# A change to a kernel

A Trainium2 kernel in Tile. Each change is traced through the code before it is run; then its result is given, and at the end why.

## The inputs

From the reference program:

~~~python
D_MODEL = 1024
BATCH = 1
SEQ = 512
DEPTH = 2
CTX_LEN = 256
GRID_W = 64
N_EVEN = (DEPTH + 1) // 2
N_ODD = DEPTH // 2
EPS = 1e-6
RET_HEADS = 4
RET_HEAD_DIM = D_MODEL // 8
RET_W = RET_HEADS * RET_HEAD_DIM
RET_CHUNK = 128
ROPE_BASE = 10000.0
ROPE_PAIRS = (RET_HEAD_DIM // 8, 3 * RET_HEAD_DIM // 16, 3 * RET_HEAD_DIM // 16)
CONV_CH = D_MODEL // 2
CONV_K = 31
EVEN_IN = 4 * RET_W + 2 * CONV_CH
EVEN_MIX = RET_W + CONV_CH
POOL_CH = D_MODEL // 2
POOL_WINDOWS = (2, 4, 8, 16)
POOL_GROUPS = len(POOL_WINDOWS)
POOL_GC = POOL_CH // POOL_GROUPS
SG_CH = D_MODEL // 2
SG_GROUPS = 4
SG_GC = SG_CH // SG_GROUPS
SG_CHUNK = 128
ODD_IN = POOL_CH + 2 * SG_CH
ODD_MIX = POOL_CH + SG_CH
D_FF = ((8 * D_MODEL // 3 + 255) // 256) * 256
kernel_name = 'hybrid_retention_conformer_pool_gmlp_prefix_dit'
_first_inputs = setup_inputs
_narrow_inputs = setup_inputs
~~~

The reference program's inputs, by name, type and shape:

~~~text
x: float32 [1, 512, 1024]
c: float32 [1, 1024]
ctx: float32 [1, 256, 1024]
c_ctx: float32 [1024]
ada_w: float32 [2, 1024, 6144]
ada_b: float32 [2, 6144]
norm_w: float32 [2, 2, 1024]
even_w_in: float32 [1, 1024, 3072]
even_w_out: float32 [1, 1024, 1024]
ret_decay_logit: float32 [1, 2, 4]
conv_dw_w: float32 [1, 31, 512]
conv_ln_w: float32 [1, 512]
conv_ln_b: float32 [1, 512]
odd_w_in: float32 [1, 1024, 1536]
odd_w_out: float32 [1, 1024, 1024]
pool_w: float32 [1, 4, 128, 128]
pool_scale: float32 [1, 512]
sg_ln_w: float32 [1, 512]
sg_ln_b: float32 [1, 512]
sg_w: float32 [1, 4, 128, 128]
sg_b: float32 [1, 4, 128]
ffn_w_gate: float32 [2, 1024, 2816]
ffn_w_up: float32 [2, 1024, 2816]
ffn_w_down: float32 [2, 2816, 1024]
final_norm_w: float32 [1024]
~~~

## The kernel

This version passes the check below. Parts that the changes do not touch are left out, as marked.

~~~python
from contextlib import ExitStack
import numpy as np
import concourse.bass as bass
import concourse.tile as tile
from concourse import mybir
from concourse._compat import with_exitstack
F32 = mybir.dt.float32
F32R = mybir.dt.float32r
BF16 = mybir.dt.bfloat16
AF = mybir.ActivationFunctionType
ALU = mybir.AluOpType
P = 128
D = 1024
KD = 8
T = 512
C = 256
NH = 4
CONV_K = 31
DFF = 2816
EPS = 1e-6
WINDOWS = (2, 4, 8, 16)
GRID_W = 64
# ... lines 23 to 29 stand in the diff
Q_AT = (5, 6, 6, 7)
Q_REST = (0.1, 0.1, 0.2, 0.2)
G_AT = (12.0, 17.0, 22.0, 27.0)
CTX_AT = (30.0, 34.0) + tuple(43.0 + 1.8 * i for i in range(8))
CSS_AT = 26.0
LW_AT = 42.0
# ... lines 36 to 40 left out
AR_BUFS = 3
ADA_AHEAD = 6
PUT_DMA = range(4, 8)
WAYS = ((19, None), (20, "slots"), (21, "slots"), (22, "f"), (23, None))
R0_AT = 4.0
PREP_D = ((0, 1), (0, 4), (1, 4))
N0 = 5
# ... lines 48 to 54 stand in the diff
PREPARED = 3
AT_ONCE = 4
LATE = 2
SIDE = 5
SIDE_FIRST = 1
SIDE_EACH = 2
# ... lines 61 to 70 stand in the diff
V_FIN = 128
V_CLW = 136
V_CLB = 140
V_PSC = 144
V_CW = 148
V_N = 272
K_ID = 0
K_EDGE = 128
K_LW = 154
# ... lines 80 to 86 left out
        lo = np.clip(t - left, 0, T - 1)
        hi = np.clip(t + right, 0, T - 1)
# ... lines 89 to 91 left out
def shape_constants():
# ... lines 93 to 106 left out
    def angles(ps, pr, pc):
        parts = []
        for q, n in zip((ps, pr, pc), PAIRS):
            freq = np.float32(10000.0) ** (-np.arange(n, dtype=np.float32) / np.float32(n))
            parts.append(q[:, None].astype(np.float32) * freq[None, :].astype(np.float32))
        return np.concatenate(parts, -1).astype(np.float32)
# ... lines 113 to 124 left out
class Plan:
    INTO = {"PE": 0.29, "DVE": 0.13, "ACT": 0.13, "POOL": 0.2, "DMA": 1.4}
    def __init__(self):
# ... lines 128 to 130 left out
        self.filler = []
        self.lead = 0.3
        self.table = None
        self.before = {}
    def begin(self):
# ... lines 136 to 140 left out
        self.read = {}
        self.begun = set()
        self.pending = set()
        self.table = None
    def keys(self, ap):
        o = ap.offset % 1024
        return [(ap.name, b) for b in range(o // 128, (o + max(1, ap.free_size()) - 1) // 128 + 1)]
    def ready(self, *aps):
        return max((self.written.get(k, 0.0) for a in aps for k in self.keys(a)), default=0.0)
    def start(self, eng, ins, out=None):
        r = self.ready(*ins)
        if out is not None:
            r = max(r, self.read.get(self.before.get(out.name), 0.0))
        return max(self.free[eng], r + self.INTO[eng] if r else 0.0)
    def run(self, eng, us, ins, out):
# ... lines 156 to 163 left out
        end = at + us
        self.free[eng] = end
        for k in self.keys(out):
            self.written[k] = end
        self.begun.add(out.name)
# ... lines 169 to 172 left out
        self.agenda.sort(key=lambda e: e[0])
# ... lines 174 to 209 left out
def trunk_kernel(ctx: ExitStack, tc: tile.TileContext, A, out: bass.AP):
    nc = tc.nc
    const = ctx.enter_context(tc.tile_pool(name="const", bufs=1))
    xres = ctx.enter_context(tc.tile_pool(name="xres", bufs=1))
    wraw = ctx.enter_context(tc.tile_pool(name="wraw", bufs=4))
    whl = ctx.enter_context(tc.tile_pool(name="whl", bufs=5))
# ... lines 216 to 218 left out
    banks = {"g": list(range(8))}
    held = [None] * 8
    cnt = [0]
    def nm(s):
        cnt[0] += 1
        return f"{s}{cnt[0]}"
    def slot(dt=F32, cols=T):
        return act.tile([P, cols], dt, name=nm("a"), tag="act")
# ... lines 227 to 230 left out
        plan.before[t.name], held[b] = held[b], t.name
        return t
    def by_use(bs):
        return sorted(bs, key=lambda b: plan.read.get(held[b], 1e9 if held[b] in plan.begun else 0.0))
# ... lines 235 to 241 left out
    gate = []
    def noted(op, fixed=0.06):
        def f(**kw):
            latest[0] = op(**kw).ins
            us = fixed + kw["in0"].free_size() / 945
            dve[0] += us
            plan.run("DVE", us, [v for n, v in kw.items() if hasattr(v, "free_size") and n != "out"], kw["out"])
        return f
    def pooled(op):
        def f(**kw):
            op(**kw)
            us = 0.35 if "in0" in kw and "in1" not in kw else 0.3 + 0.165 * kw["out"].free_size()
            plan.run("POOL", us, [v for n, v in kw.items() if hasattr(v, "free_size") and n != "out"], kw["out"])
        return f
    def ACT(**kw):
        last_act[0] = nc.scalar.activation(**kw).ins
        table = kw["func"] if kw["func"] in (AF.Exp, AF.Silu, AF.Gelu, AF.Sigmoid) else None
        more = [kw[n] for n in ("scale", "bias") if hasattr(kw.get(n), "free_size")]
        us = 0.1 + kw["in_"].free_size() / 1200 + 0.09 * len(more) + (1.3 if table and table != plan.table else 0.0)
        if plan.on:
            plan.table = table or plan.table
        plan.run("ACT", us, [kw["in_"]] + more, kw["out"])
# ... lines 264 to 270 left out
        nc.tensor.matmul(ps, L, R, start=start, stop=stop)
        plan.run("PE", us, (L, R), ps)
    def add_dma(out, in_):
        nc.gpsimd.dma_start(out=out, in_=in_, accum_op=ALU.add)
        if plan.on:
            plan.free["POOL"] = plan.start("POOL", (out, in_)) + 1.04
        plan.run("DMA", 0.1 + 4.2 * in_.free_size() / 1024, (out, in_), out)
    TT = noted(nc.vector.tensor_tensor)
# ... lines 279 to 282 left out
    vec = const.tile([P, V_N], F32, name="vec")
# ... lines 284 to 302 left out
    cbx = const.tile([P, D], F32, name="cbx")
    filler = []
    pace = {"rate": 0.0, "due": 0.0, "place": False, "lead": LEAD}
    def place(piece):
# ... lines 307 to 314 left out
    def tick(us):
# ... lines 316 to 324 left out
        elif filler:
            pace["due"] += us * pace["rate"]
            while filler and pace["due"] >= filler[0][0]:
                cost, piece = filler.pop(0)
# ... lines 329 to 334 left out
        agenda.sort(key=lambda e: e[0])
# ... lines 336 to 338 left out
    def drain(keep=0):
        while len(filler) > keep:
            place(filler.pop(0)[1])
    def low_part(lo, src, hi, name):
        def steps():
            by_dma = name in DL
# ... lines 345 to 358 left out
    def split_w(raw, cols, name, pool=None):
        hi = (pool or whl).tile([P, 1024], F32R, name=nm("wh"), tag="wh")
        lo = (pool or whl).tile([P, 1024], F32R, name=nm("wl"), tag="wl")
# ... lines 362 to 364 left out
    def load_w(w, k0, kn, c0, cn, name=None):
        per = 1024 // cn
        res = []
        with tc.high_priority(offset=AHEAD):
            for a in range(0, kn, per):
                n = min(kn - a, per)
                raw = wraw.tile([P, 1024], F32, name=nm("raw"), tag="raw")
                r0 = (k0 + a) * P
                nc.sync.dma_start(out=raw[:, :n * cn].rearrange("p (k c) -> p k c", c=cn),
                                  in_=w[r0:r0 + n * P, c0:c0 + cn].rearrange("(k p) c -> p k c", p=P))
                with ExitStack() as behind:
                    for ins in gate:
                        behind.enter_context(tc.issue_after(ins))
                    hi, lo = split_w(raw[:, :n * cn], n * cn, name)
                for k in range(n):
                    s = slice(k * cn, (k + 1) * cn)
                    res.append((hi[:, s], lo[:, s]))
        return res
    extra = [None]
    def feeder(order):
        raw = []
        W = {o[3]: [] for o in order}
        todo = list(order)
        def fetch():
            if len(raw) < len(order):
                w, r0, c0 = order[len(raw)][:3]
                r = wraw.tile([P, 1024], F32, name=nm("raw"), tag="raw")
# ... lines 392 to 409 left out
        MM(ps, L, R, start=first, stop=last)
        tick(4 * R.shape[1] / 2400)
    def split(src, cols=T, name=None):
        hi = slot(F32R)
        lo = slot(F32R)
        ACT(out=hi[:, :cols], in_=src, func=AF.Copy)
        low_part(lo[:, :cols], src, hi[:, :cols], name)
        return hi[:, :cols], lo[:, :cols]
    def mm3(ps, L, R, first, last):
        (lh, ll), (rh, rl) = L, R
        MM(ps, lh, rl, start=first, stop=False)
        MM(ps, lh, rh, start=False, stop=False)
        MM(ps, ll, rh, start=False, stop=last)
# ... lines 423 to 425 left out
    def paired(tiles, operands, after=lambda k: None):
# ... lines 427 to 434 left out
    def gemm(w, kn, c0, ntile, rhs, evac, k0=0, name=None):
        cn = ntile * P
        per = 1024 // cn
        ps = [bank() for _ in range(ntile)]
        for ka in range(0, kn, per):
            kb = min(kn, ka + per)
            W = load_w(w, k0 + ka, kb - ka, c0, cn, name)
            for i in range(ntile):
                for k in range(ka, kb):
                    hi, lo = W[k - ka]
                    s = slice(i * P, (i + 1) * P)
                    mm3(ps[i], (hi[:, s], lo[:, s]), rhs[k], k == 0, k == kn - 1)
        for i in range(ntile):
            evac(i, ps[i])
    def gemm_acc(w, k0, kn, rhs, gate, name=None):
        for half in range(2):
            def ev(i, ps):
                d = half * 4 + i
                STT(out=xT[d], in0=ps, scalar=gate[:, d:d + 1], in1=xT[d], op0=ALU.mult, op1=ALU.add)
            gemm(w, kn, half * 512, 4, rhs, ev, k0, name)
    def rstd_diag(ss, mean_scale):
        n = ss.shape[1]
        nt = n // P
# ... lines 458 to 481 left out
        TT(out=sums[1], in0=sums[0], in1=sums[1], op=ALU.add)
        return sums[1]
    def norm_half(c, sums, scales, h, ready):
# ... lines 485 to 488 left out
        nt = n // P
# ... lines 490 to 493 left out
        TS(out=v, in0=p4[:, :nt], scalar1=1.0 / D, scalar2=EPS, op0=ALU.mult, op1=ALU.add)
# ... lines 495 to 497 left out
        a, s = scales()
# ... lines 499 to 505 left out
        def sub():
            k, kw = late.pop(0)
            STT(**kw)
            ready.append(k)
        for k in range(KD):
# ... lines 511 to 516 left out
            late.append((k, dict(out=lo, in0=t, scalar=s[:, k:k + 1], in1=hi.bitcast(F32),
                                 op0=ALU.add, op1=ALU.subtract)))
# ... lines 519 to 524 left out
        gate[:] = latest[0], last_act[0]
    def residuals(last, finish, prep=(), at_once=AT_ONCE, end=False):
# ... lines 527 to 529 left out
        def residual(d, i, ps, put, sums):
# ... lines 531 to 533 left out
            if end and (i, d) == (1, KD - 1):
# ... lines 535 to 543 left out
            if switch[0]:
                ACT(out=first, in_=q[:, :4], func=switch.pop())
                switch.append(None)
            if end and (i, d) == (1, KD - 2):
# ... lines 548 to 552 left out
            if sums:
                TT(out=q, in0=sums.pop(), in1=q, op=ALU.add)
# ... lines 555 to 558 left out
        for i, c in enumerate(HALVES):
            sums = []
            d = 0
            while d < KD:
                m = at_once if i == d == 0 else 1
                for j, (ps, put) in enumerate(last(range(d, d + m), c)):
                    plan.spawn(residual(d + j, i, ps, put, sums))
                    for _ in range(prep.count((i, d + j))):
# ... lines 567 to 570 left out
    def bridge(last, scales, head, prepare, prep, at_once=AT_ONCE):
        h = [(slot(F32R), slot(F32R)) for _ in range(KD)]
        ready = [[], []]
        prepare_next[0] = prepare
        residuals(last, lambda i, sums: norm_half(HALVES[i], sums, scales, h, ready[i]), prep, at_once)
        for i, c in enumerate(HALVES):
            for k in head(c, h):
                plan.until(lambda: k in ready[i])
        return h
    def put_of(d, ps, c, gate):
        return lambda: STT(out=xT[d][:, c], in0=ps, scalar=gate[:, d:d + 1], in1=xT[d][:, c],
                           op0=ALU.mult, op1=ALU.add)
    def last_of(W, rhs, gate):
        def last(ds, c):
            ps = [bank()[:, :256] for _ in ds]
            for k in range(4):
                for d, p in zip(ds, ps):
# ... lines 588 to 595 stand in the diff
            fetch()
        for _ in range(PREPARED):
            prepare()
        with tc.manual_schedule(engines=by_hand):
            banks.update(g=list(range(7)), m=[7])
            plan.begin()
            switch[0] = func
            h = bridge(last_of(W, rhs, gate), scales, lambda c, h: head(V, c, h), prepare, prep)
            end()
            plan.on = False
        banks.update(g=list(range(BANKS_G)), m=list(range(BANKS_G, 8)))
        return h
    def gate_half(W, sg):
        def head(c, h):
            ps = [bank() for _ in range(4)]
            late = LATE if c.start else 0
            for k in range(KD):
                yield k
                for i in range(4):
                    for j in range(k + 1) if i == 3 and k == late else (k,) if i < 3 or k > late else ():
                        mm3(ps[i][:, :256], cols_of(W[j], i), (h[j][0][:, c], h[j][1][:, c]), j == 0, j == KD - 1)
            for i in range(4):
                ACT(out=sg[i][:, c], in_=ps[i][:, :256], func=AF.Silu)
        return head
    def scale_vec(scale, l, i):
        a = const.tile([P, KD], F32, name=nm("av"))
        o = V_NORM + (2 * l + i) * 8
        STT(out=a, in0=scale, scalar=1.0, in1=vec[:, o:o + 8], op0=ALU.add, op1=ALU.mult)
        return a
    mods = {}
    araw = [None]
    def row_dot(raw, row, dst, last=True):
        STT(out=raw if last else dump, in0=raw, scalar=1.0, in1=row, op0=ALU.mult, op1=ALU.mult, accum_out=dst)
    def ada(l, m):
        acc = const.tile([P, KD], F32, name=nm("acc"))
        md = const.tile([P, KD], F32, name=nm("mod"))
        mods[(l, m)] = md
        def piece(d):
            def f():
                raw = araw[0].tile([P, D], F32, name=nm("ar"), tag="ar", bufs=AR_BUFS)
                r0 = m * D + d * P
                nc.sync.dma_start(out=raw, in_=A["ada_wT"][l, r0:r0 + P, :])
                row_dot(raw, cbx, acc[:, d:d + 1])
                if d == KD - 1:
                    o = V_ADAB + 48 * l + 8 * m
# ... lines 641 to 646 stand in the diff
        todo = [(m, d) for m in which for d in range(KD)]
        for m in which:
            mods[(0, m)] = const.tile([P, KD], F32, name=nm("mod"))
        def load():
            if len(raws) == len(todo):
                return
            m, d = todo[len(raws)]
            w = A["ada_wT"][0, m * D + d * P:m * D + (d + 1) * P, :]
            if len(raws) < n_ar:
                raw = araw[0].tile([P, D], F32, name=nm("ar"), tag="ar", bufs=AR_BUFS)
                nc.sync.dma_start(out=raw, in_=w)
                raws[(m, d)] = raw[:, :T], raw[:, T:]
            else:
                raws[(m, d)] = slot(), slot()
                for i, raw in enumerate(raws[(m, d)]):
                    nc.sync.dma_start(out=raw, in_=w[:, i * T:(i + 1) * T])
        def piece(m, d, i):
            def f():
                row_dot(raws[(m, d)][i], cbx[:, i * T:(i + 1) * T], accs[m][:, d, i:i + 1])
                if i:
                    load()
                if i and d == KD - 1:
                    acc = accs[m]
                    TT(out=mods[(0, m)], in0=acc[:, :, 0], in1=acc[:, :, 1], op=ALU.add)
                    o = V_ADAB + 8 * m
                    TT(out=mods[(0, m)], in0=mods[(0, m)], in1=vec[:, o:o + 8], op=ALU.add)
            return f
        return load, [(0.65, piece(m, d, i)) for m, d in todo for i in range(2)]
    def even_start(pool):
        w_in = A["even_w_in"]
        def load_ada(k):
            raws = []
            for m in range(2):
                if k < HOLD:
                    raw = pool.tile([P, D], F32, name=nm("ar"), tag="ar", bufs=START_BUFS)
                else:
                    raw = whl.tile([P, D], F32, name=nm("ar"), tag=("wh", "wl")[m])
                r0 = m * D + k * P
                nc.sync.dma_start(out=raw, in_=A["ada_wT"][0, r0:r0 + P, :])
                raws.append(raw)
            return raws
        crow = []
        for i in range(2):
            cr = pool.tile([P, D], F32, name=nm("ar"), tag="ar", bufs=START_BUFS)
            nc.gpsimd.dma_start(out=cr[0:1, :], in_=A["c2"][i:i + 1, :])
# ... lines 692 to 694 left out
        def load_wr(k):
            wr = wraw.tile([P, D], F32, name=nm("raw"), tag="raw")
            nc.sync.dma_start(out=wr, in_=w_in[k * P:(k + 1) * P, 2048:3072])
            wrs.append(wr)
        cacc = const.tile([P, 2, KD], F32, name="cacc")
        acol = const.tile([P, KD], F32, name="acol")
        xacc = const.tile([P, 2, KD], F32, name="xacc")
        adab = vec[:, V_ADAB:V_ADAB + 16].rearrange("p (m d) -> p m d", m=2)
        cbc = pool.tile([P, D], F32, name="cbc")
        hx = []
        def warm(n, rhs):
            ps = bank()
            for _ in range(n):
                MM(ps[:, :256], ones, rhs[:, :256], start=True, stop=True)
        def c_rows(i, cb):
            for j in range(2):
                s = slice(j * T, (j + 1) * T)
                ps = bank()
                MM(ps, ones[0:1, :], crow[i][0:1, s], start=True, stop=True)
                yield lambda s=s, ps=ps: ACT(out=cb[:, s], in_=ps, func=AF.Silu)
        def dots(k, m):
            row_dot(raws[k][m], cbx, xacc[:, m, k:k + 1], last=False)
        def cols(k):
            TT(out=xacc[:, :, k:k + 1], in0=xacc[:, :, k:k + 1], in1=adab[:, :, k:k + 1], op=ALU.add)
            STT(out=acol[:, k:k + 1], in0=xacc[:, 1, k:k + 1], scalar=1.0, in1=vec[:, V_NORM + k:V_NORM + k + 1],
                op0=ALU.add, op1=ALU.mult)
        def hi_of(src):
            hi = slot(F32R)
            ACT(out=hi, in_=src, func=AF.Copy)
            return hi
        def lo_of(src, hi):
            lo = slot(F32R)
            TT(out=lo, in0=src, in1=hi.bitcast(F32), op=ALU.subtract)
            return lo
        def ctx_dot(k, m):
            row_dot(raws[k][m], cbc, cacc[:, m, k:k + 1])
        Wq = []
        q_raw = []
        def q_load():
            wr = wraw.tile([P, 1024], F32, name=nm("raw"), tag="raw")
# ... lines 735 to 738 left out
        def q_split():
            n = len(Wq)
            Wq.append(split(q_raw[n // 2][:, n % 2 * T:(n % 2 + 1) * T], name='q'))
        raws.append(load_ada(0))
        nc.sync.dma_start(out=vec, in_=A["vec"])
        load_wr(0)
        lg = const.tile([P, 8], F32, name="lg")
        z1 = sm(8, "z1")
        TS(out=z1, in0=lgz, scalar1=-1.0, scalar2=None, op0=ALU.mult)
        TT(out=z1, in0=z1, in1=lgz, op=ALU.min)
# ... lines 749 to 751 left out
        for k in range(KD):
# ... lines 753 to 778 left out
            if k == 4:
                rows = list(c_rows(0, cbx))
        for f in rows:
            f()
        TT(out=sums[1], in0=sums[0], in1=sums[1], op=ALU.add)
# ... lines 784 to 791 left out
        rows = list(c_rows(1, cbc))
# ... lines 793 to 806 left out
        ps = [bank() for _ in range(8)]
        ps = ps[4:] + ps[:4]
        for k in range(KD):
# ... lines 810 to 813 left out
            else:
                W = [(wh[0], lo_of(wrs[k][:, :T], wh[0]))]
# ... lines 816 to 824 left out
            if k:
                W = [(wh[0], lo_of(wrs[k][:, :T], wh[0]))]
# ... lines 827 to 857 left out
        for _ in range(N0):
# ... lines 859 to 869 left out
    def even_mix(dpool, hx, us, ctx_cols, cacc, lg, nlg, Wq):
        araw[0] = dpool
# ... lines 872 to 876 left out
        order = [(w_in, 2 * b * P, c0, name, name) for c0, name in ((1536, "g"), (512, "k"), (1024, "v")) for b in range(4)]
# ... lines 878 to 882 left out
        W, fetch, prepare = feeder(order)
        for _ in range(2):
# ... lines 885 to 896 left out
        def tap(i, n):
            def f():
                j = order_j[n]
                wcol = cwc[:, i * CONV_K + j:i * CONV_K + j + 1]
                o, src = span(j)
                if n == 0:
                    cv[i] = slot()
                    ACT(out=cv[i], in_=us[i], func=AF.Copy, scale=wcol)
                else:
                    STT(out=cv[i][:, o], in0=us[i][:, src], scalar=wcol, in1=cv[i][:, o], op0=ALU.mult, op1=ALU.add)
# ... lines 907 to 930 left out
        for n, piece in enumerate(late):
            taps.insert(LATE_STEP * n, piece)
        for n, piece in enumerate(ada(0, 2)):
# ... lines 934 to 964 left out
        for i, ps in paired(range(NH), lambda i, k: (cols_of(Wq[k], i), hx[k])):
            Q.append(rope(ps, T, rope_x[0], rope_x[1]))
        sg = []
# ... lines 968 to 971 left out
        ps = [bank() for _ in range(4)]
# ... lines 973 to 982 left out
        def state_decay():
            for lt in range(2):
                for d in range(2):
                    k0 = K_LW + 2 * lt + d
# ... lines 987 to 992 left out
        for i, ps in paired(range(NH), lambda i, k: (cols_of(W["k"][k], i), hx[k])):
            kx.append(rope(ps, T, rope_x[0], rope_x[1]))
        kc = []
        for j, ps in paired(range(2), lambda j, k: (cols_of(hc[k], j), W["k"][k]), lambda k: k < KD - 1 and after(k)):
# ... lines 997 to 1008 left out
        for j, ps in paired(range(2), lambda j, k: (cols_of(hc[k], j), W["v"][k])):
# ... lines 1010 to 1057 left out
        for j, ps in paired(range(4), lambda j, k: (cols_of(hx[k], j), W["v"][k]), freed):
# ... lines 1059 to 1161 left out
        def side_taps(n):
            for _ in range(min(n, len(side))):
                j = side.pop(0)
                o, src = span(j)
# ... lines 1166 to 1172 left out
        plan.filler = filler
        plan.begin()
        filler.append((0.0, lambda: plan.spawn(conv_norm())))
        load, dots = ada_ahead((3, 4), 3)
        for _ in range(ADA_AHEAD):
# ... lines 1178 to 1212 left out
        banks.update(g=by_use(range(5)), m=by_use([5, 6, 7])[::-1])
        ps = [bank() for _ in range(4)]
# ... lines 1215 to 1237 left out
        banks.update(g=by_use(range(7)), m=[7])
        a = []
        def scales():
            if not a:
                drain()
                a.append(scale_vec(mods[(0, 4)], 0, 1))
            return a[0], mods[(0, 3)]
        sg4 = [slot() for _ in range(4)]
        h = bridge(last, scales, gate_half(W["f"], sg4), prepare, PREP_D, 1)
        plan.on = False
        return h, sg4
    def v_half(V, c, h):
        tiles = range(c.start // P, c.stop // P)
        ps = [bank() for _ in tiles]
        v_banks.extend(ps)
        for k in range(KD):
            yield k
            for j, p in zip(tiles, ps):
                s = slice(j * P, (j + 1) * P)
# ... lines 1257 to 1259 left out
    def v_end():
        for ps in v_banks:
            v = slot()
            ACT(out=v, in_=ps, func=AF.Gelu)
            vn.append(v)
    def odd_layer(dpool, hx):
        w_in = A["odd_w_in"]
        bcr = [dpool.tile([P, T], F32, name=f"bc{i}") for i in range(3)]
        for i in range(3):
            nc.scalar.dma_start(out=bcr[i], in_=A["rows"][i:i + 1, :].partition_broadcast(P))
        sgw = dpool.tile([P, T], F32, name="sgw")
        nc.scalar.dma_start(out=sgw, in_=A["sg_wT"])
        plw = dpool.tile([P, T], F32, name="plw")
        nc.scalar.dma_start(out=plw.rearrange("p (g d) -> p g d", g=4),
                            in_=A["pool_w"].rearrange("g c d -> c g d"))
        for v in vn:
# ... lines 1276 to 1283 left out
            TS(out=v, in0=v, scalar1=mv[:, 0:1], scalar2=r[:, 0:1], op0=ALU.subtract, op1=ALU.mult)
# ... lines 1285 to 1287 left out
        pw = split(plw)
        pooled = []
        def ev_p(i, ps):
# ... lines 1291 to 1294 left out
            t = dpool.tile([P, n], F32, name=nm("pp"), tag="pp", bufs=2)
            nc.vector.memset(t[:, 0:PAD], 0.0)
            nc.vector.memset(t[:, PAD + T:], 0.0)
            ACT(out=t[:, PAD:PAD + T], in_=ps, func=AF.Copy)
            cur, span, ln = t, 1, n
            while span < w:
                nx = dpool.tile([P, n], F32, name=nm("pq"), tag="pq", bufs=2)
# ... lines 1302 to 1306 left out
            STT(out=m, in0=cur[:, o:o + T], scalar=1.0 / w, in1=t[:, PAD:PAD + T], op0=ALU.mult, op1=ALU.subtract)
            ko = K_EDGE + sum(x - 1 for x in WINDOWS[:i])
            for a0, n0, kk in ((0, left, ko), (T - right, right, ko + left)):
                if n0:
                    TT(out=m[:, a0:a0 + n0], in0=cur[:, o + a0:o + a0 + n0], in1=kst[:, kk:kk + n0], op=ALU.mult)
                    TT(out=m[:, a0:a0 + n0], in0=m[:, a0:a0 + n0], in1=t[:, PAD + a0:PAD + a0 + n0],
                       op=ALU.subtract)
            pooled.append(split(m))
        gemm(w_in, KD, 0, 4, hx, ev_p, name='op')
        u = []
        def ev_u(i, ps):
            t = slot()
            ACT(out=t, in_=ps, func=AF.Gelu)
            u.append(t)
        gemm(w_in, KD, 512, 4, hx, ev_u, name='ou')
        pool_cat = []
        for g in range(4):
            s = slice(g * P, (g + 1) * P)
# ... lines 1325 to 1327 left out
            ACT(out=t, in_=ps, func=AF.Copy, scale=vec[:, V_PSC + g:V_PSC + g + 1])
            pool_cat.append(split(t))
        sg_cat = []
        for g in range(4):
            ps = bank()
            for n in range(4):
                nc.tensor.matmul(ps[:, n * P:(n + 1) * P], vn[n][:, g * P:(g + 1) * P],
                                 sgw[:, g * P:(g + 1) * P], start=True, stop=True)
            t = slot()
            TT(out=t.rearrange("p (n q) -> p n q", n=4), in0=ps.rearrange("p (n q) -> p n q", n=4),
               in1=bcr[2][:, g * P:(g + 1) * P].unsqueeze(1).broadcast_to([P, 4, P]), op=ALU.add)
# ... lines 1339 to 1380 stand in the diff
            self.last.append(None)
            return len(self.loads) - 1
        def fetch(self):
            while len(self.raws) < len(self.loads):
                n = len(self.raws)
                if n >= self.RAWS and self.last[n - self.RAWS] >= len(self.made):
                    return
                key, w, r0, rows, c0, cn = self.loads[n]
                own = n % self.RAWS >= 4
                raw = (self.pool if own else wraw).tile([P, 1024], F32, name=nm("raw"), tag="rawx" if own else "raw",
                                                        **({"bufs": self.RAWS - 4} if own else {}))
# ... lines 1392 to 1398 stand in the diff
                self.last[u] = n
            self.preps.append((key, sums))
            return n
        def sums(self, n):
            while self.summed < min(n, len(self.preps)):
                f = self.preps[self.summed][1]
                self.summed += 1
                if f:
                    f()
        def ahead(self, n):
            while len(self.made) < min(n, len(self.preps)):
                self.sums(len(self.made) + 1)
# ... lines 1411 to 1426 stand in the diff
        n1, n2 = HALVES
        n = n1.stop
        B = {"11": [tuple(x[:, n1] for x in h[k]) for k in range(4)],
             "21": [tuple(x[:, n1] for x in h[4 + k]) for k in range(4)],
             "22": [tuple(x[:, n2] for x in h[4 + k]) for k in range(4)]}
        F = {}
        def quarter(name, j, c):
            def f():
                t = F[name] = pool.tile([P, 4 * n], F32, name=nm("gp"), tag="gp")
                for k in range(4):
                    hi, lo = h[4 * j + k]
                    TT(out=t[:, k * n:(k + 1) * n], in0=hi[:, c].bitcast(F32), in1=lo[:, c].bitcast(F32), op=ALU.add)
# ... lines 1439 to 1445 stand in the diff
            def g():
                B[name] = []
                for c in (slice(0, T), slice(T, 2 * T)):
                    hi, lo = split(F[f][:, c])
                    B[name] += [(hi[:, :n], lo[:, :n]), (hi[:, n:], lo[:, n:])]
            return g
# ... lines 1452 to 1454 left out
    class Gate:
        def __init__(self, pool, nt, later):
            self.np, self.later = nt // 2, later
            self.t = [pool.tile([P, 1024], F32, name=nm("gp"), tag="gp") for _ in range(2)]
# ... lines 1459 to 1462 left out
        def put(self, i, j, ps, sb=None):
            o = self.at(i, j)
            if sb is None:
                ACT(out=o, in_=self.view(ps), func=AF.Silu)
            else:
                TT(out=o, in0=self.view(ps), in1=self.view(sb), op=ALU.add)
                self.later.append(lambda: ACT(out=o, in_=o, func=AF.Silu))
    class Up:
        def __init__(self, gate):
            self.g = gate
        def put(self, i, j, ps, sb=None):
            o = self.g.at(i, j)
            if sb is not None:
                t = slot()[:, :sb.free_size()]
# ... lines 1477 to 1483 stand in the diff
        g5 = mods[(l, 5)]
# ... lines 1485 to 1490 stand in the diff
            per, cn = 8 // nt, nt * P
            for ka in range(0, kn, per):
                key = (w.name, w.offset, r0 + ka, c0)
                i = line.load(key, w, r0 + ka, per, c0, cn)
                m = line.prep(key, [i])
                def f(ka=ka, m=m):
                    if not ps:
                        ps.extend(bank() for _ in range(nt))
                    hi, lo = line.made[m]
                    for i in range(nt):
                        for k in range(ka, ka + per):
                            s = slice((k - ka) * cn + i * P, (k - ka) * cn + (i + 1) * P)
                            mm3(ps[i], (hi[:, s], lo[:, s]), rhs()[k], k == 0, k == kn - 1)
                steps.append((f, (lambda: [done(i, p) for i, p in enumerate(ps)]) if ka + per == kn else None))
        def down(f0, nt, G):
            for half in range(2):
                def put(i, ps, half=half):
                    d = half * 4 + i
                    STT(out=xT[d], in0=ps, scalar=g5[:, d:d + 1], in1=xT[d], op0=ALU.mult, op1=ALU.add)
                straight(wd, f0, nt, half * T, lambda: G, put)
        def seven(w, c0, nt, B, make):
            hw = nt // 2 * P
            cols = slice(0, nt // 2 * n)
            key = lambda x: (w.name, w.offset, c0, x)
            q = line.q
            load = {}
            for x, r0, cc in (("11", 0, c0), ("21", 0, c0 + hw), ("22", 4, c0 + hw), ("12", 4, c0)):
                load[x] = line.load(key(x), w, r0, 4, cc, hw)
            def s2():
                q[key("s1")] = combine(q[key("21")], q[key("22")], ALU.add)
                q[key("s2")] = combine(q[key("s1")], q[key("11")], ALU.subtract)
            def s3():
                q[key("s3")] = combine(q[key("11")], q[key("21")], ALU.subtract, q[key("21")])
            def s4():
                q[key("s4")] = combine(q[key("12")], q[key("s2")], ALU.subtract, q[key("12")])
            acc, tmp = {}, {}
            def product(to, a, b, fresh, after, uses=(), sums=None):
                m = line.prep(key(a), [load[x] for x in uses], sums)
                def f():
                    hi, lo = line.made[m]
                    if fresh:
                        acc[to] = bank()
                    for p in range(nt // 2):
                        for k in range(4):
                            s = slice(k * hw + p * P, k * hw + (p + 1) * P)
                            o = acc[to][:, p * n:(p + 1) * n]
                            rh, rl = B[b][k]
                            for j, (x, y) in enumerate(((hi, rl), (hi, rh), (lo, rh))):
                                nc.tensor.matmul(o, x[:, s], y, start=fresh and p == k == j == 0, stop=False,
                                                 skip_group_check=True)
                steps.append((f, lambda: after(acc[to][:, cols])))
            def first(ps):
                tmp["out"] = make()
                tmp["u"] = slot()[:, cols]
                ACT(out=tmp["u"], in_=ps, func=AF.Copy)
# ... lines 1546 to 1557 left out
        def rows_of(gate, G):
            def half(t):
                def f():
                    if gate().np == 1:
                        hi, lo = slot(F32R), slot(F32R)
                    else:
                        hi, lo = (pool.tile([P, 1024], F32R, name=nm("gp"), tag="gp") for _ in range(2))
                    for m in range(gate().np):
                        s = slice(m * T, (m + 1) * T)
                        ACT(out=hi[:, s], in_=gate().t[t][:, s], func=AF.Copy)
                        TT(out=lo[:, s], in0=gate().t[t][:, s], in1=hi[:, s].bitcast(F32), op=ALU.subtract)
                        G.append((hi[:, s], lo[:, s]))
# ... lines 1570 to 1572 left out
        def up(c0, sg, nt):
            G = []
            def ev_up(i, ps):
                t = sg[i]
                TT(out=t, in0=ps, in1=t, op=ALU.mult)
                G.append((slot(F32R), slot(F32R)))
                ACT(out=G[i][0], in_=t, func=AF.Copy)
                for j in range(max(0, i - 1), i + 1 if i == nt - 1 else i):
                    TT(out=G[j][1], in0=sg[j], in1=G[j][0].bitcast(F32), op=ALU.subtract)
            straight(wu, 0, KD, c0, lambda: h, ev_up, nt)
            return G
        def ev_gate(i, ps):
# ... lines 1585 to 1590 stand in the diff
        down(0, 4, G)
        f0, done = 6, (4, 2, up(4 * P, sg1, 2))
        for nt in SEVENS:
            gt = []
            def new(gt=gt, nt=nt):
                gt.append(Gate(pool, nt, later))
                return gt[0]
            seven(wg, f0 * P, nt, B, new)
            if done and f0 + nt < DFF // P:
                down(*done)
                done = None
            seven(wu, f0 * P, nt, B, lambda gt=gt: Up(gt[0]))
            G = []
            steps.append((None, lambda gt=gt, G=G: filler.extend(rows_of(lambda: gt[0], G))))
            if done:
                down(*done)
            done = f0, nt, G
            f0 += nt
        W = []
        for c0 in (0, T):
            for k in range(0, 4, 2):
                key = ("last", c0, k)
                W.append(line.prep(key, [line.load(key, wd, done[0] + k, 2, c0, T)]))
        with tc.manual_schedule(engines=by_hand):
            with tc.high_priority(offset=AHEAD), ExitStack() as behind:
                for ins in gate_of_h:
# ... lines 1617 to 1622 stand in the diff
                    after()
                    continue
                f()
                m += 1
                line.sums(m + DEPTH)
                todo, later[:] = later[:], []
                if after:
                    after()
                line.ahead(m + DEPTH)
                for g in todo:
                    g()
# ... lines 1634 to 1640 stand in the diff
        cut = [[(hi[:, s], lo[:, s]) for hi, lo in Wt[2 * c:2 * c + 2] for s in (slice(0, T), slice(T, 2 * T))] for c in range(2)]
        return end(cut, done[2], g5)
    by_hand |= {mybir.EngineType.DVE, mybir.EngineType.Activation, mybir.EngineType.PE}
    with ExitStack() as even:
        with tc.manual_schedule(engines=by_hand):
            with tc.tile_pool(name="start", bufs=1) as pool:
                begun = even_start(pool)
# ... lines 1648 to 1666 stand in the diff
        n = HALVES[0].stop
        def finish(i, sums):
            c = HALVES[i]
            p4 = [bank("m"), bank()]
            for m, q in enumerate(sums):
                yield [q]
# ... lines 1673 to 1676 left out
            for j in range(2):
                TS(out=v[:, j:j + 1], in0=p4[j][:, :1], scalar1=1.0 / D, scalar2=EPS, op0=ALU.mult, op1=ALU.add)
# ... lines 1679 to 1687 left out
            for k in range(0, KD, 2):
                o = slot()
                for d in range(2):
                    STT(out=o[:, n * d:n * (d + 1)], in0=xT[k + d][:, c],
                        scalar=vec[:, V_FIN + k + d:V_FIN + k + d + 1], in1=pb, op0=ALU.mult, op1=ALU.mult)
# ... lines 1693 to 1696 left out
                over.append(True)
        over = []
        with tc.manual_schedule(engines=by_hand):
            plan.begin()
            residuals(last_of(W, rhs, gate), finish, end=True)
            plan.until(lambda: over)
# ... lines 1703 to 1709 stand in the diff
    f = {n: np.asarray(a) for n, a in inputs.items()}
    cont = np.ascontiguousarray
    def cols(v):
        return v.reshape(-1, P).T
    vec = np.concatenate([
        cols(f["ada_b"]), cols(f["norm_w"]), cols(f["final_norm_w"]), cols(f["conv_ln_w"][0]),
# ... lines 1716 to 1719 left out
    arrays = {
        "xT": cont(f["x"][0].T),
        "ctxT": cont(f["ctx"][0].T),
        "vec": cont(vec),
        "kst": kst, "lin": lin, "rope": rope,
        "ret_decay_logit": cont(f["ret_decay_logit"][0].reshape(1, 8)),
        "rows": cont(np.stack([f["sg_ln_w"][0], f["sg_ln_b"][0], f["sg_b"][0].reshape(512)])),
# ... lines 1727 to 1729 left out
        "ada_wT": cont(f["ada_w"].transpose(0, 2, 1)),
        "even_w_in": cont(f["even_w_in"][0]),
        "even_w_out": cont(f["even_w_out"][0]),
        "odd_w_in": cont(f["odd_w_in"][0]),
        "odd_w_out": cont(f["odd_w_out"][0]),
        "ffn_w_gate": cont(f["ffn_w_gate"]),
        "ffn_w_up": cont(f["ffn_w_up"]),
        "ffn_w_down": cont(f["ffn_w_down"]),
    }
    nc = bacc.Bacc("TRN2", target_bir_lowering=False, num_devices=1)
    A = {n: nc.dram_tensor(f"in_{n}", a.shape, F32, kind="ExternalInput").ap() for n, a in arrays.items()}
    out = nc.dram_tensor("outT", (D, T), F32, kind="ExternalOutput").ap()
    with tile.TileContext(nc) as tc:
        trunk_kernel(tc, A, out)
    r = run_bass_kernel_spmd(nc, [{f"in_{n}": a for n, a in arrays.items()}], core_ids=[0])
    return cont(r.results[0]["outT"].T)[None]
~~~

## The check

Each version is built for the chip and then run in the instruction-level simulator with its race detector on. The run must end, and the outputs must be finite and agree with the reference within bounds. A version can fail by a data race, a semaphore race, a deadlock, NaN or inf, wrong values, a read of memory that it has not written, or a refusal by the build. The simulator fills memory that was never written with NaN and refuses most reads of bytes that still belong to an earlier tile. Tile gives a tile its slot at its first write; tiles of one tag take their slots in the order in which the code first writes them, while other ready work may be reordered; a deadlock over slots is found when the kernel is built.

## Change 1, to the kernel above

~~~diff
--- before.py
+++ after.py
@@ -23,7 +23,7 @@
 HALVES = (slice(0, 256), slice(256, 512))
 PAIRS = (16, 24, 24)
 AHEAD = 100
-ADA_RATE = 0.25
+ADA_RATE = 0.12
 START_BUFS = 6
 DL = ('q', 'k', 'v', 'r', 'c', 'f')
 LEAD = 2.0
@@ -48,7 +48,7 @@
 PREP = 0.6
 ADA_AT = 3
 BANKS_G = 6
-WAY_V = ("extra", "extra", None, None)
+WAY_V = ("slots", "slots", None, None)
 WAY_F = ("extra", None, "slots", None)
 PREP_V = ((1, 6),)
 PREP_F = ((1, 6),)
@@ -61,10 +61,11 @@
 SIDE_STEP = 3.5
 LATE_STEP = 2
 COLD = 3.0
-PIECES = (8, 6, 4, 4)
 SEVENS = (4, 4, 4, 4)
 GP_BUFS = 6
 DEPTH = 5
+SPARE = 2
+BY_DMA = 8
 FILLS = (0, 1, 1, 0, 1, 1, 1, 1, 2, 2, 2)
 V_ADAB = 0
 V_NORM = 96
@@ -588,8 +589,7 @@
                     mm3(p, cols_of(W[d // 4][k], d % 4), (rhs[k][0][:, c], rhs[k][1][:, c]), k == 0, k == 3)
             return [(p, put_of(d, p, c, gate)) for d, p in zip(ds, ps)]
         return last
-    def cross(w, k0, rhs, gate, name, order, scales, head, prep, func, end=lambda: None):
-        W = [load_w(w, k0, 4, c0, 512, name) for c0 in (0, 512)]
+    def cross(W, rhs, gate, order, scales, head, prep, func, end=lambda: None):
         drain()
         V, fetch, prepare = feeder(order)
         for _ in order:
@@ -641,6 +641,26 @@
                     TT(out=md, in0=acc, in1=vec[:, o:o + 8], op=ALU.add)
             return f
         return [(1.2, piece(d)) for d in range(KD)]
+    def ada_row(pool, which):
+        raw = pool.tile([P, D], F32, name=nm("ar"), tag="ar")
+        todo = [(l, m, d) for l, m in which for d in range(KD)]
+        accs = {}
+        for l, m in which:
+            accs[(l, m)] = const.tile([P, KD], F32, name=nm("acc"))
+            mods[(l, m)] = const.tile([P, KD], F32, name=nm("mod"))
+        def load(n):
+            if n < len(todo):
+                l, m, d = todo[n]
+                nc.sync.dma_start(out=raw, in_=A["ada_wT"][l, m * D + d * P:m * D + (d + 1) * P, :])
+        def piece(n, l, m, d):
+            def f():
+                row_dot(raw, cbx, accs[(l, m)][:, d:d + 1])
+                load(n + 1)
+                if d == KD - 1:
+                    o = V_ADAB + 48 * l + 8 * m
+                    TT(out=mods[(l, m)], in0=accs[(l, m)], in1=vec[:, o:o + 8], op=ALU.add)
+            return f
+        return lambda: load(0), [(1.2, piece(n, *t)) for n, t in enumerate(todo)]
     def ada_ahead(which, n_ar):
         accs = {m: const.tile([P, KD, 2], F32, name=nm("acc")) for m in which}
         raws = {}
@@ -1339,42 +1359,21 @@
             TT(out=t, in0=t, in1=u[g], op=ALU.mult)
             sg_cat.append(split(t))
         gemm_acc(A["odd_w_out"], 0, 4, pool_cat, mods[(1, 2)], 'oa')
+        drain()
         a = scale_vec(mods[(1, 4)], 1, 1)
         sg = [slot() for _ in range(4)]
         order = [(A["ffn_w_gate"][1], 2 * b * P, 0, "f", WAY_F[b]) for b in range(4)]
-        h = cross(A["odd_w_out"], 4, sg_cat, mods[(1, 2)], 'ol', order, lambda: (a, mods[(1, 3)]),
+        W = [load_w(A["odd_w_out"], 4, 4, c0, 512, 'ol') for c0 in (0, 512)]
+        h = cross(W, sg_cat, mods[(1, 2)], order, lambda: (a, mods[(1, 3)]),
                   lambda V, c, h: gate_half(V["f"], sg)(c, h), PREP_F, AF.Silu)
         return h, sg
-    def ffn(l, begun, end):
-        wg, wu, wd = A["ffn_w_gate"][l], A["ffn_w_up"][l], A["ffn_w_down"][l]
-        h, sg0 = begun
-        g5 = mods[(l, 5)]
-        f0 = 0
-        for nf in PIECES:
-            G = []
-            for fa in range(0, nf, 4):
-                nt = min(4, nf - fa)
-                c0 = (f0 + fa) * P
-                sg = sg0 if c0 == 0 else [slot() for _ in range(nt)]
-                def ev_gate(i, ps, c=slice(0, T)):
-                    ACT(out=sg[i][:, c], in_=ps, func=AF.Silu)
-                def ev_up(i, ps):
-                    TT(out=sg[i], in0=ps, in1=sg[i], op=ALU.mult)
-                    G.append(split(sg[i]))
-                if c0:
-                    gemm(wg, KD, c0, nt, h, ev_gate, name=f'g{l}')
-                gemm(wu, KD, c0, nt, h, ev_up, name=f'u{l}' if c0 else f'v{l}')
-            if f0 + nf < DFF // P:
-                gemm_acc(wd, f0, nf, G, g5, f'd{l}')
-            else:
-                return end(wd, f0, G, g5, f'l{l}')
-            f0 += nf
     class Line:
-        RAWS = 6
+        RAWS = 5
         def __init__(self, pool):
             self.pool = pool
             self.loads, self.last, self.raws = [], [], []
             self.preps, self.made, self.summed = [], [], 0
+            self.by_dma = set()
             self.q = {}
         def load(self, key, w, r0, rows, c0, cn):
             self.loads.append((key, w, r0, rows, c0, cn))
@@ -1392,7 +1391,7 @@
                 nc.sync.dma_start(out=raw[:, :rows * cn].rearrange("p (k c) -> p k c", c=cn),
                                   in_=w[r0 * P:(r0 + rows) * P, c0:c0 + cn].rearrange("(k p) c -> p k c", p=P))
                 self.raws.append(raw)
-                self.q[key] = [raw[:, x:x + T] for x in range(0, rows * cn, T)]
+                self.q[key] = [raw[:, :rows * cn]]
         def prep(self, key, uses, sums=None):
             n = len(self.preps)
             for u in uses:
@@ -1411,16 +1410,25 @@
                 src = self.q[self.preps[len(self.made)][0]]
                 hi = whl.tile([P, 1024], F32R, name=nm("wh"), tag="wh")
                 lo = whl.tile([P, 1024], F32R, name=nm("wl"), tag="wl")
-                for i, x in enumerate(src):
-                    ACT(out=hi[:, i * T:(i + 1) * T], in_=x, func=AF.Copy)
-                for i, x in enumerate(src):
-                    c = slice(i * T, (i + 1) * T)
-                    TT(out=lo[:, c], in0=x, in1=hi[:, c].bitcast(F32), op=ALU.subtract)
+                w = src[0].free_size()
+                parts = [(x, slice(i * w, (i + 1) * w)) for i, x in enumerate(src)]
+                for x, c in parts:
+                    ACT(out=hi[:, c], in_=x, func=AF.Copy)
+                for x, c in parts:
+                    if len(self.made) in self.by_dma:
+                        ACT(out=lo[:, c], in_=hi[:, c].bitcast(F32), func=AF.Copy, scale=-1.0)
+                        add_dma(lo[:, c].bitcast(F32), x)
+                    else:
+                        TT(out=lo[:, c], in0=x, in1=hi[:, c].bitcast(F32), op=ALU.subtract)
                 self.made.append((hi, lo))
                 self.fetch()
     def combine(a, b, op, out=None):
-        out = out or [slot() for _ in a]
-        for o, x, y in zip(out, a, b):
+        out = out or [slot() for _ in range(2)]
+        k = max(len(out), len(a), len(b))
+        def cut(t):
+            n = t[0].free_size() // (k // len(t))
+            return [x[:, i:i + n] for x in t for i in range(0, x.free_size(), n)]
+        for o, x, y in zip(cut(out), cut(a), cut(b)):
             TT(out=o, in0=x, in1=y, op=op)
         return out
     def blocks(h, pool):
@@ -1439,7 +1447,7 @@
             return f
         def sub(out, a, b):
             def f():
-                o, x, y = ([t[:, :T], t[:, T:]] for t in (F[out], F[a], F[b]))
+                o, x, y = ([F[t]] for t in (out, a, b))
                 combine(x, y, ALU.subtract, o)
             return f
         def both(name, f):
@@ -1477,7 +1485,7 @@
                 TT(out=t, in0=ps, in1=sb, op=ALU.add)
                 ps = t
             TT(out=o, in0=self.g.view(ps), in1=o, op=ALU.mult)
-    def ffn_seven(l, begun, end, pool):
+    def ffn(l, begun, end, pool, spare, by_dma):
         gate_of_h = list(gate)
         wg, wu, wd = A["ffn_w_gate"][l], A["ffn_w_up"][l], A["ffn_w_down"][l]
         h, sg0 = begun
@@ -1485,6 +1493,7 @@
         line = Line(pool)
         steps = []
         later, filler = [], []
+        start_spare, spare = spare
         n = HALVES[0].stop
         def straight(w, r0, kn, c0, rhs, done, nt=4):
             ps = []
@@ -1585,6 +1594,7 @@
             sg1.append(slot())
             ACT(out=sg1[i], in_=ps, func=AF.Silu)
         sg1 = []
+        line.by_dma.update(range(by_dma))
         filler.extend(made_of_h)
         G = up(0, sg0, 4)
         straight(wg, 0, KD, 4 * P, lambda: h, ev_gate, 2)
@@ -1617,6 +1627,7 @@
                     behind.enter_context(tc.issue_after(ins))
                 line.fetch()
                 line.ahead(DEPTH)
+            start_spare()
             m = 0
             for f, after in steps:
                 if f is None:
@@ -1634,7 +1645,9 @@
                 for _ in range(FILLS[m] if m < len(FILLS) else 1):
                     if filler:
                         filler.pop(0)()
-            for g in later + filler:
+                if spare and (m <= KD or m % SPARE == 0):
+                    spare.pop(0)[1]()
+            for g in later + filler + [f for _, f in spare]:
                 g()
         banks.update(g=list(range(BANKS_G)), m=list(range(BANKS_G, 8)))
         Wt = [line.made[i] for i in W]
@@ -1648,19 +1661,17 @@
             banks.update(g=[0, 1, 2, 3], m=[4, 5, 6, 7])
             begun = even_mix(even.enter_context(tc.tile_pool(name="even", bufs=1)), *begun)
     banks.update(g=list(range(BANKS_G)), m=list(range(BANKS_G, 8)))
-    with tc.tile_pool(name="ada", bufs=1) as pool, tc.tile_pool(name="more", bufs=2) as extra[0]:
-        araw[0] = pool
-        filler.extend(ada(0, 5))
-        for m in range(6):
-            filler.extend(ada(1, m))
-        pace["rate"] = ADA_RATE
-        pace["place"] = True
-        def to_odd(w, k0, rhs, gate, name):
-            drain()
-            a = scale_vec(mods[(1, 1)], 1, 0)
-            order = [(A["odd_w_in"], 2 * b * P, 1024, "v", WAY_V[b]) for b in range(4)]
-            return cross(w, k0, rhs, gate, name, order, lambda: (a, mods[(1, 0)]), v_half, PREP_V, AF.Gelu, v_end)
-        hx = ffn(0, begun, to_odd)
+    def to_odd(W, rhs, gate):
+        a = scale_vec(mods[(1, 1)], 1, 0)
+        order = [(A["odd_w_in"], 2 * b * P, 1024, "v", WAY_V[b]) for b in range(4)]
+        return cross(W, rhs, gate, order, lambda: (a, mods[(1, 0)]), v_half, PREP_V, AF.Gelu, v_end)
+    ar = ctx.enter_context(tc.tile_pool(name="ada", bufs=1))
+    banks.update(g=list(range(8)), m=list(range(BANKS_G, 8)))
+    with tc.tile_pool(name="gp", bufs=GP_BUFS) as pool:
+        hx = ffn(0, begun, to_odd, pool, ada_row(ar, [(0, 5)] + [(1, m) for m in range(4)]), BY_DMA)
+    start, filler[:] = ada_row(ar, [(1, 4)])
+    pace.update(rate=ADA_RATE, due=0.0, place=True)
+    start()
     with tc.tile_pool(name="odd", bufs=1) as pool, tc.tile_pool(name="one", bufs=1) as extra[0]:
         begun = odd_layer(pool, hx)
     def tail(W, rhs, gate):
@@ -1703,7 +1714,7 @@
             plan.on = False
     banks.update(g=list(range(8)), m=list(range(BANKS_G, 8)))
     with tc.tile_pool(name="gp", bufs=GP_BUFS) as pool:
-        ffn_seven(1, begun, tail, pool)
+        ffn(1, begun, tail, pool, ada_row(ar, [(1, 5)]), 0)
 def kernel(**inputs):
     import concourse.bacc as bacc
     from concourse.bass_utils import run_bass_kernel_spmd
~~~

### Trace

1. Hunks in order.
- `ADA_RATE` 0.25 to 0.12: filler pacing only.
- `WAY_V` "extra" to "slots": the V weight halves of layer 1's first two pieces move into `act` slots; pool `more` is removed.
- `PIECES` removed; `SPARE = 2`, `BY_DMA = 8` added.
- `cross` takes `W` ready-made.
- New `ada_row`: one `raw` tile in pool `ada` (tag "ar", bufs 1), reloaded in place; new `accs`, `mods`.
- `odd_layer`: `drain()` before `scale_vec(mods[(1, 4)])`; `W` loaded there.
- Old `ffn` removed; `RAWS` 6 to 5 ("rawx" bufs 1); `by_dma` set.
- `q[key]` becomes one wide piece; `ahead` gains an ACT plus `add_dma` path; `combine` re-cuts its operands; `sub` runs at full width.
- `ffn_seven` renamed `ffn`, with `spare` pieces run between steps.
- Top level: layer 0 uses this `ffn` with a `gp` pool and all 8 banks in "g".

2. Is each `mods` entry written before its first read? Layer 0's `todo` is (0,5),(1,0),(1,1),(1,2),(1,3): 40 pieces, with pieces 0 to 7 for (0,5). The rule is `if spare and (m <= KD or m % SPARE == 0)`, applied after `m += 1`.
- `up`: nt=4, per = 2, kn = 8, so 4 steps, m = 1..4.
- Gate `straight` with nt=2: per = 4, 2 steps, m = 5, 6.
- `down(0, 4, G)` half 0: kn = 4, per 2, m = 7, 8. If `blocks` or the hidden lines add steps first, `put` only comes later.
- The first `put` reads `g5[:, d:d + 1]` in `after()` of step m = 8.

3. Order inside trip m = 8: `f()`, `m += 1`, `line.sums`, `if after: after()`, `line.ahead`, todo, fillers, then the spare pop. Pops at m = 1..7 run pieces 0..6. Piece 7, which holds `TT(out=mods[(l, m)], ...)`, runs at the end of trip 8, after `after()`. On that count the STT would read `mods[(0, 5)]` before its only write. The count rests on the step order, so step 4 checks it.

4. The printed order is `G = up(0, sg0, 4)`, `straight(wg, 0, KD, 4 * P, lambda: h, ev_gate, 2)`, then `down(0, 4, G)`. The listing marks lines 1585 to 1590 as standing in the diff. The hunk shows `sg1.append`, `ACT`, `sg1 = []`, `filler.extend(made_of_h)`, `G = up(...)` and `straight(...)`: six old lines, 1585 to 1590. `down(0, 4, G)` follows directly, so no step lies between. Lines 1485 to 1490 are `line`, `steps`, `later, filler`, `n`, `def straight`, `ps = []`, and none adds a step. The line that makes `made_of_h` is printed nowhere; it feeds `filler`, not `steps`.

5. Recount with `straight`. `steps.append((f, done-lambda if ka + per == kn else None))`.
- `up`: `straight(wu, 0, KD, c0, ..., nt)` with nt=4 gives ka = 0, 2, 4, 6: four steps.
- Gate with nt=2: per = 8//2 = 4, ka = 0, 4: two steps.
- `down`: `straight(wd, f0, nt, half * T, lambda: G, put)` has kn = nt = 4 and default nt = 4, so per = 2 and ka = 0, 2. The second of these is step 8, and its `after` runs `put` for d = 0..3.

The index of step 3 holds: step 8 is the first read.

6. Position of the pop. The last `ffn` hunk starts with `for _ in range(FILLS[m] ...)` at old line 1634, after `for g in todo: g()` at 1632 and 1633, at loop-body depth. `start_spare()` calls `load(0)` only and runs no piece. So before `after()` at m = 8, seven pieces have run, d = 0..6, and `d == KD - 1` has not been reached. The bound `m <= KD` gives exactly 8 pops by the end of trip 8, one trip too late for half 0. Half 1, at m = 10, is in time.

7. Consequence. `STT(out=xT[d], in0=ps, scalar=g5[:, d:d + 1], in1=xT[d], ...)` is traced before the TT that writes `mods[(0, 5)]`. Dependencies follow trace order, so the later TT is ordered after these reads as a write-after-read, and the pair is not a race. The tile's first write is that TT, so the four STTs read `const` bytes that nothing has written under that name. In the old code, `ada(1, 5)` was drained long before `ffn_seven`. Layer 1 repeats the fault with `mods[(1, 5)]` through `ada_row(ar, [(1, 5)])`.

8. Other `mods`. The remainder `[f for _, f in spare]` runs at the loop's end, before `end(cut, ...)` calls `to_odd`, so (1,0) to (1,3) are written before `scale_vec(mods[(1, 1)])`. (1,4) is closed by the new `drain()` ahead of `scale_vec(mods[(1, 4)], 1, 1)`.

9. The "ar" tile. `row_dot` writes `raw` in place, then `load(n + 1)` overwrites it by DMA. It is one tile, so Tile orders the DMA behind the STT. Three `raw` tiles share one slot in turn: the first one's last reader is piece 39, traced before the second `start()`, and the second's last reader is in the `drain()` before layer 1's `start_spare()`. No cycle forms.

10. The `add_dma` path, preps 0 to 7 of layer 0: four `up`, two gate, two `down`, each with `src` one raw of 1024 columns.
- ACT writes `-hi` into `lo`, and `add_dma(lo.bitcast(F32), x)` adds raw, giving raw − hi.
- The Trainium skill's page "DMA: Bandwidth & Descriptors" allows accumulation only on GpSimd's queue, and `nc.gpsimd.dma_start` is that queue. The bitcast makes both sides fp32, so no cast occurs.
- The same page warns of another access overlapping the accumulate. The ACT write before it and the matmul read after it both name tile `lo` and are ordered by Tile.

11. `combine`. With nt = 4, hw = 256, and a raw is 4 × 256 = 1024 columns. In `s2`, `out` is two slots and k = 2, so a one-piece operand is cut at n = 1024//2 = 512 and a two-piece operand at 512//1 = 512. `s3` has k = 1 and runs at 1024 in place. `s4` has out and a as one piece and b as two, k = 2, cut into matching halves. In `ahead`, `w` is 1024 or 512 and covers the same columns as before.

12. `RAWS = 5`. `seven` loads four raws, and five slots hold them. `fetch` returns while `last[n - RAWS] >= len(made)`, so load n is traced only after the last prep that uses load n − 5. Indices n%5 in 0..3 use "raw" (4 slots) and 4 uses "rawx" (1 slot), so each load uses the tag of load n − 5. Lines 1546 to 1557, which set `uses`, are left out.

13. Space and slots. The `ada` pool's 4 KiB now stays for the rest of the kernel, and "rawx" shrinks by 4 KiB. The size of `act` and the `feeder` lines for "slots" are left out, so no total can be formed.

14. Weighing. The fault of steps 5 to 7 is certain on every schedule, since it lies in trace order: `put` at m = 8 reads `mods[(0, 5)]` one piece before its write. It is met first in layer 0's `ffn`. It should show as a read of unwritten memory; NaN in `xT` is the second form, and a refusal at build of a read before any write is the third. A slot deadlock from `WAY_V` is only possible. The forecast is a read of never-written memory.

Verdict before the run: it reads memory that it has not written, or goes out of bounds (chance of passing: 10 in 100).

### Result

The version read memory that it had not written, or went out of bounds.

~~~text
RuntimeError: Attempt to read data for sbuf tensor mod556_2910 (id: 479) accessed memory that's uninitialized
~~~

## Trying a fix

Steps 3 and 5 to 7 found it. The unwritten `mod556` is very likely `md`-style tile `mods[(0, 5)]`, read by trip 8's `put`. The message names no instruction. All eight pieces must precede that `after()`; moving the pop also mends layer 1, which shares the loop.

~~~diff
--- before.py
+++ after.py
@@ -1638,4 +1638,6 @@
                 line.sums(m + DEPTH)
                 todo, later[:] = later[:], []
+                if spare and (m <= KD or m % SPARE == 0):
+                    spare.pop(0)[1]()
                 if after:
                     after()
@@ -1646,6 +1648,4 @@
                     if filler:
                         filler.pop(0)()
-                if spare and (m <= KD or m % SPARE == 0):
-                    spare.pop(0)[1]()
             for g in later + filler + [f for _, f in spare]:
                 g()
~~~

Trips 1 to 8 now run pieces 0 to 7 before their `after()`, so the final TT writes `mods[(0, 5)]` or `mods[(1, 5)]` before the first `put` reads it. No tile or slot is added, and the build already accepted the space. The dots wait only on loads issued earlier. The main risk is a later fault hidden by the early stop: the accumulating DMA path, `combine`, or the "slots" halves. Chance of passing: 84 in 100.

The patched version passed the check.

The run confirms that the pop's new place ends the refused read and that no later part of change 1 fails the check; the patched version was not run on a chip. The patch cures the fault and keeps the number of pieces that each trip pops: one in each of trips 1 to 8, then one in every second trip. It gives up having each trip's `after()` come before its dot.

## Why change 1 failed

Tile takes dependencies in the order of the trace: a read takes the value of the writes traced before it, and a write traced later is only ordered behind it. The case turns on the pop's place after `after()` in the loop body. In the kernel before the change, the filler pieces of `ada` supplied this vector; here `ffn` itself writes it.

A chip would be harmed too (not run): `xT[0]` to `xT[3]` would receive `ps` scaled by stale SBUF bytes.

The trace in hindsight. Steps 3, 5 and 6 decided it, and their counts hold. The `uses` in step 12 and the space and slot question in step 13 rested on left-out lines. The patched version differs from the failing one only in the place of the pop, so it settles for the check the doubts on `WAY_V`, `RAWS = 5`, space and the `add_dma` path. The repeat in layer 1, named in step 7, is removed by the same repair. The message settles the form: a refused read, neither NaN nor a build refusal.

To carry over. When a value's producer is split into pieces popped inside the loop that consumes it, count the pops traced before the first reader, noting whether the pop stands before or after the reader in the loop body. A bound equal to the number of pieces is one trip late if the first reader stands in the trip of the last pop and the pop comes after it.
